# A change to a kernel

A Trainium2 kernel in raw Bass. Each change is traced through the code before it is run; then its result is given, and at the end why.

## The inputs

From the reference program:

~~~python
D_MODEL = 1024
BATCH = 1
SEQ = 256
DEPTH = 2
CHUNK = 64
Q_BLOCK = 128
NORM_EPS = 1e-6
DA_HEADS = 4
DA_DK = 64
DA_DV = 2 * DA_DK
HG_HEADS = 4
HG_DK = 128
HG_DV = 128
ML_HEADS = 4
ML_DK = 128
ML_DV = 128
ML_CONV = 4
N_BRANCH = 3
BRANCH_W = 512
D_FF = 2816
N_EXPERTS = 8
TOP_K = 2
N_DENSE = (DEPTH + 1) // 2
N_MOE = DEPTH // 2
A_QK = DA_HEADS * DA_DK
COLS = (('a_q1', A_QK), ('a_q2', A_QK), ('a_k1', A_QK), ('a_k2', A_QK),
        ('a_v', DA_HEADS * DA_DV),
        ('b_q', HG_HEADS * HG_DK), ('b_f', HG_HEADS * HG_DK),
        ('b_i', HG_HEADS * HG_DV), ('b_g', HG_HEADS * HG_DV),
        ('c_qk', 2 * ML_HEADS * ML_DK), ('c_v', ML_HEADS * ML_DV),
        ('c_o', ML_HEADS * ML_DV), ('c_i', ML_HEADS), ('c_f', ML_HEADS),
        ('gate', N_BRANCH * D_MODEL))
COL_NAMES = tuple(n for n, _ in COLS)
COL_OFFSETS = tuple(int(v) for v in np.cumsum([s for _, s in COLS])[:-1])
D_IN = sum(s for _, s in COLS)
HEAD_DIM = 64
BLOCK = 128
def setup_inputs(seed=0):
    out = dict(first_inputs(seed))
    for name, value in second_inputs(seed + 1).items():
        if name != "x":
            out[name + "_2"] = value
    return out
def setup_inputs(seed=0):
    import zlib
    import numpy as np
    out = dict(_drawn_inputs(seed))
    spreads = {}
    factors = {'norm1_w': 4.677,
     'norm2_w': 2.999,
     'c_conv_b': 6.889,
     'a_qnorm_w': 8.0,
     'a_knorm_w': 7.431,
     'a_lambda_q1': 4.753,
     'a_lambda_k1': 4.701,
     'a_lambda_q2': 5.926,
     'a_lambda_k2': 5.13,
     'a_subln_w': 8.0,
     'b_lb_logits': 3.675,
     'b_gnorm_w': 8.0,
     'c_igate_b': 64.0,
     'c_norm_w': 8.0,
     'moe_router_b': 6.972,
     'norm_g_2': 8.0,
     'fox_q_norm_2': 8.0,
     'fox_k_norm_2': 8.0,
     'dsw_q_norm_2': 8.0,
     'dsw_k_norm_2': 8.0}
    for name, (base, spread) in spreads.items():
        noise = np.random.default_rng([zlib.crc32(name.encode()), seed]).standard_normal(out[name].shape)
        drawn = base * np.exp(spread * noise) if base else spread * noise
        out[name] = __import__('jax').numpy.asarray(drawn.astype(out[name].dtype))
    for name, factor in factors.items():
        out[name] = (out[name] * factor).astype(out[name].dtype)
    return out
~~~

## The kernel

This version passes the check below. Parts that the changes do not touch are left out, as marked.

~~~python
import math
from contextlib import ExitStack, contextmanager
import numpy as np
import concourse.bass as bass
from concourse import mybir
F32 = mybir.dt.float32
I32 = mybir.dt.int32
ACT = mybir.ActivationFunctionType
ALU = mybir.AluOpType
X = mybir.AxisListType.X
P = 128
D = 1024
KC = D // P
T = 2
S = T * P
DEPTH = 2
UNIT = 2048
UC = UNIT // KC
RING = 11
RING_MIX = 7
RING_DSW = 6
WC = 2 * UC
KH = KC // 2
D_FF = 2816
FG = D_FF // UC
NE = 8
EXPERT_UNITS = 3 * FG
CAP = 96
# ... lines 29 to 37 left out
NEG = -1e30
HEADS = 4
# ... lines 40 to 45 left out
LEAD = (1, 4, 6)
# ... lines 47 to 56 left out
DSW_BLOCKS = ((0, 1), (3, 2))
DSW_WIDE = 4
SUMMED = ("act", "dve", "act", "act", "dve", "dve", "act")
# ... lines 60 to 65 left out
SHIFTED = ("n10", "n20", "n11", "n21")
# ... lines 67 to 69 left out
def dsw_units(q):
    first = summed_units(*DSW_BLOCKS[0]) if q else [(kh, b) for b in DSW_BLOCKS[0] for kh in range(2)]
# ... lines 72 to 90 left out
FFN_PARTS = [([(0, j) for j in range(20, 24)] + [(1, j) for j in range(24)])[(3 * g + 1) * (g > 0):3 * g + 4]
             for g in range(FG - 1)]
def stream_plan():
    def mixer(l):
        first = [("lead" if j in LEAD else "mod", l, j) for j in range(8)] if l == 0 else []
        pairs = [(name, l, j + o) for j in range(8) for name, o in (("b", 0), ("part", 8))[:2 - l]]
        parts = [("gate", 0, 8), ("branch", 0, 2)]
# ... lines 98 to 102 left out
    def ffn(name, e):
# ... lines 104 to 109 left out
    before = mixer(0) + ffn("f", 0) + mixer(1)
    experts = [u for e in range(NE) for u in ffn("m", e)]
    after = [("fox", 0, 4 * q + j) for q in range(QUADS) for j in FOX_ORDER] + [("foxo", 0, j) for j in range(4)]
    after += [("dsw", 0, 10 * q + j) for q in range(QUADS) for j in range(10)] + [("dswo", 0, j) for j in range(4)]
    return before, experts, after
def ring_plan():
    before, experts, after = stream_plan()
    experts = experts * (1 + len(PASSES))
    fills, last, out = [0] * RING, [None] * RING, []
    at, freed, order = 0, {"part": 0, "": 0}, list(range(RING_MIX))
    for name, l, j in before + experts + after:
        in_ffn = name[:2] in ("w1", "w2", "w3") or (name == "part" and (l == 1 or j >= 20))
        n = RING if in_ffn else RING_DSW if name[:3] == "dsw" else RING_MIX
        if out and n != kind:
            order, at = sorted(range(min(n, RING_MIX)), key=lambda s: last[s][0]), 0
# ... lines 125 to 135 left out
class Count:
    def __init__(self, sem):
        self.sem, self.n, self.turn = sem, 0, 0
    def more(self, n=1):
        self.n += n
        return self.sem, self.n + self.turn
    def at(self, n):
# ... lines 143 to 151 left out
            assert c.n - start[c] == n, (c.sem, c.n - start[c], n)
            c.turn, c.n = 0, start[c] + n * times
def two_blocks(nc, stream, cols_d, rows_d, bgate_d, x_d, pos_d, out_d, stop=None):
    n_before, n_experts, n_after = (len(u) for u in stream_plan())
# ... lines 156 to 161 stand in the diff
    parts_at = {p: n for n, p in enumerate(parts_order)}
    parts_by = {g: [(l, j // 4) for l, j in (FFN_PARTS[g - 2] if g >= 2 else []) if j % 4 == 3] for g in range(FG)}
    ctx = ExitStack()
    with ctx:
# ... lines 166 to 169 left out
        ring = sb("ring", P, RING, UNIT)
        W = ring[:, RING_MIX:RING, :].rearrange("p a b -> p (a b)")
        x = sb("x_rows", P, T, D)
        hT = sb("hT", P, KC, S)
        RW = 2560
        RA = sb("RA", P, T, RW)
        RB = sb("RB", P, T, RW)
        YT = sb("YT", P, 3, HEADS, S)
# ... lines 178 to 193 left out
        cond = sb("cond", P, KC)
# ... lines 195 to 227 left out
        ps = ctx.enter_context(nc.psum_tensor("ps", [P, 8, 512], F32))
        PART = [part_sum[:, :], QT2[:, 2048:3072]]
# ... lines 230 to 240 left out
        landed = [sem(f"landed{s}") for s in range(RING)]
        unit_done = sem("unit_done")
# ... lines 243 to 282 left out
        def bank_of(eng, key, turn=None):
            bank, s, v = full[key]
            eng.wait_ge(s, v if turn is None else turn * gain[s] + v)
            return bank
# ... lines 287 to 295 left out
        B_E, B_KP, B_B, B_Q, B_QP, B_K = (heads_T(a) for a in (0, 1024, 2048, 3072, 4096, 5632))
# ... lines 297 to 315 left out
        D_QT = [a.rearrange("p (v s) -> p v s", v=12) for a in (W[:, 0:3072], QT2[:, :])]
        OG = YT[:, :, :, :].rearrange("p b h s -> p (b h s)")[:, 0:T * D].rearrange("p (t d) -> p t d", t=T)
        S_TOP = part_sum[:, :].rearrange("p (i k s) -> p i k s", i=2, k=KH)
        S_LOW = YT[:, 2, :, :].rearrange("p h s -> p (h s)").rearrange("p (i k s) -> p i k s", i=2, k=KH)
# ... lines 320 to 327 stand in the diff
        def unit_k(s, k):
            return ring[:, s, k % KH * WC:(k % KH + 1) * WC]
        def unit_half(s, i):
            return by_k(ring[:, s, i * 2 * WC:(i + 1) * 2 * WC])
        gate_h = RA[:, 0, 0:1024].rearrange("p (n c) -> p n c", n=2)
        actT = RA[:, 1, 0:1024].rearrange("p (n k s) -> p n k s", n=2, k=2)
# ... lines 334 to 340 stand in the diff
        pick = flatY[:, 2 * D:2 * D + S].rearrange("p (t s) -> p t s", t=T)
        back = flatY[:, 2 * D + S:2 * D + 2 * S].rearrange("p (t s) -> p t s", t=T)
        pairs = [part_sum[:, 128 * i:128 * (i + 1)].rearrange("p (t i e) -> p t i e", t=T, i=NE) for i in range(2)]
        route = lambda o, n: small[:, o:o + T * n].rearrange("p (t e) -> p t e", t=T)
# ... lines 345 to 350 left out
        def _(pe):
# ... lines 352 to 354 left out
            from_dve, from_act = Count(dve_gave_pe), Count(act_gave_pe)
            freed = {}
            state = {"unit": 0, "U": 0, "T": 0, "S": 0}
            def free(bank):
                if bank in freed:
                    c, n = freed[bank]
                    pe.wait_ge(*c.at(n))
            def taken_by(who, banks, key, parts=1):
                c = took[who]
                for i in range(parts):
                    c.more()
                    ticket[key, i] = (who, c.n)
                for b in banks:
                    freed[b] = (c, c.n)
                ticket[key] = (who, c.n)
            def need(key):
                who, n = ticket[key]
                pe.wait_ge(*took[who].at(n))
# ... lines 373 to 380 left out
            def landed_unit(turn=None, base_fill=None):
                u = state["unit"]
                state["unit"] += 1
                s, fill, _ = plan[u]
                if turn is None:
                    pe.wait_ge(landed[s], 16 * fill)
                else:
                    pe.wait_ge(landed[s], turn * (16 * 3) + 16 * fill)
                return s
            def skip_unit():
                state["unit"] += 1
            def rows_unit(who, key, turn=None, tiles=T, lhs=None):
# ... lines 393 to 399 left out
                m.then_inc(unit_done, 1)
# ... lines 401 to 410 left out
            def columns_unit(who, key):
                s = landed_unit()
                b = next_bank("U")
                for c in range(2):
                    m = columns(s, b, c, 0, T)
                m.then_inc(unit_done, 1)
                unit_full(who, [b], key)
# ... lines 418 to 434 left out
            def lead_units(tag, units, by_columns=False, order=(0, 1)):
# ... lines 436 to 440 left out
                at = [(landed_unit(), next_bank("U")) for _ in units]
                for t in order:
                    if t == order[1]:
                        norm_turn(tag, t)
                    for i, ((s, b), (who, key)) in enumerate(zip(at, units)):
# ... lines 446 to 450 left out
                        if t == order[1]:
                            m.then_inc(unit_done, 1)
                            unit_full(who, [b], key)
            def unit_full(who, banks, key):
                done.more()
                full[key] = (banks[0], unit_done, done.n)
                taken_by(who, banks, key)
            def finish(m, who, banks, key, parts=1, later=False):
                c, sem_ = (for_dve, burst_for_dve) if who == "dve" else (for_act, burst_for_act)
                for m_ in m if isinstance(m, list) else [m]:
                    c.more()
                    m_.then_inc(sem_, 1)
                full[key] = (banks[0], sem_, c.n)
                if not later:
                    taken_by(who, banks, key, parts)
# ... lines 466 to 470 left out
            def norm_turn(tag, t):
                pe.wait_ge(*from_dve.more())
                ticket[tag, "rows", t] = from_dve.n
                for g in range(2):
                    transposes("act" if g and tag in SHIFTED else "dve", (tag, t, g),
                               [RB[:, t, (4 * g + i) * P:(4 * g + i + 1) * P] for i in range(4)],
                               parts=4 if tag in SHIFTED else 1)
            def mod_spread(l, part):
                pe.wait_ge(part_done, len(LEAD) + 4 * parts_at[l, part] + 4)
                acc = PART[parts_at[l, part] % 2]
                if part in (2, 5):
                    for i in range(2):
                        b = next_bank("T")
                        m = pe.matmul(ps[:, b, :], ones[:, :], acc[:, 512 * i:512 * (i + 1)],
                                      start=True, stop=True)
                        finish(m, "dve", [b], ("modp", l, part, i))
                else:
                    b = next_bank("T")
                    for i in range(8):
                        ms = [pe.matmul(ps[o:o + 64, b, i:i + 1], acc[:, i * P + o:i * P + o + 64], ones[:, 0:1],
                                        start=True, stop=True) for o in (0, 64)]
                    finish(ms, "dve", [b], ("modp", l, part, 0))
# ... lines 493 to 499 left out
            def mod(l, units):
                for j in units:
# ... lines 502 to 511 left out
                    m.then_inc(unit_done, 1)
                    unit_full("dve", [b], ("mod", l, j))
            def diff_attention(l):
# ... lines 515 to 551 left out
                else:
# ... lines 553 to 557 left out
                    m.then_inc(unit_done, 1)
# ... lines 559 to 579 left out
            def hgrn(l):
                Qb, Kb, Qp, Kp, att, attx = B_Q, B_K, B_QP, B_KP, B_ATT, B_ATTX
                columns_unit("act", ("c", l, 0))
                for n in range(len(LEVELS) + 1):
# ... lines 584 to 596 left out
                    for i, (t, h) in enumerate(ATT):
                        at = {1: [(h % 2, 0, 1)], 2: [(j, j, j + 1) for j in (0, 2)]}.get(
# ... lines 599 to 633 left out
            def mlstm(l):
# ... lines 635 to 637 left out
                pe.wait_ge(*from_act.more())
# ... lines 639 to 650 left out
                pe.wait_ge(*from_act.more())
# ... lines 652 to 657 left out
                for h in range(HEADS):
# ... lines 659 to 661 left out
                    if h % 2:
                        m.then_inc(unit_done, 1)
# ... lines 664 to 672 left out
            def merge(l, br):
                need(("yT", l, br, T - 1))
                for j in range(2):
# ... lines 676 to 681 left out
                    m.then_inc(unit_done, 1)
                    unit_full("dve", [b, b + 1], ("branch", l, br, j))
            def project(tag, src_ready, then=None):
# ... lines 685 to 689 left out
                at = []
                for t in range(T):
                    need((tag, t, 1))
                    for j in range(4):
# ... lines 694 to 704 left out
                        if t:
                            m.then_inc(unit_done, 1)
# ... lines 707 to 763 left out
            def back_to_tokens():
                for n in range(2):
                    pe.wait_ge(*from_dve.more())
                    for t in range(T):
                        b = (6, 0)[t] + n
                        free(b)
                        m = pe.matmul(ps[:, b, :], back[0:CAP, t, :], slot_rows[0:CAP, n * 512:(n + 1) * 512],
# ... lines 771 to 782 stand in the diff
                            for k in range(2):
                                m = pe.matmul(ps[:, 4 + 2 * t + n, :], actT[:, g % 2, k, t * P:(t + 1) * P],
                                              ring[:, s, k * D + n * 512:k * D + n * 512 + 512],
                                              start=g == 0 and k == 0, stop=g == FG - 1 and k == 1)
                    if only == [0]:
                        return m
                    m.then_inc(unit_done, 1)
                    done.more()
                    full["y", l, 1] = (4, unit_done, done.n)
                for g in range(FG):
# ... lines 793 to 810 stand in the diff
                        mod_spread(*part)
                    m = down(g, s1, [0])
                    for_dve.more()
                    m.then_inc(burst_for_dve, 1)
                    full["y", l, 0] = (4, burst_for_dve, for_dve.n)
                    taken_by("dve", [4, 5], ("y", l, 0))
# ... lines 817 to 820 left out
            def expert_unit(who, key, turn):
                s = landed_unit(turn)
                b = next_bank("U")
                for c in range(2):
                    for k in range(KC):
                        for j in range(2):
# ... lines 827 to 829 left out
                            if c and k == KC - 1:
                                m.then_inc(unit_done, 1)
# ... lines 832 to 835 left out
            def expert_down(l, g, turn):
# ... lines 837 to 850 left out
                for g_, s_ in kept:
                    for k in range(2):
                        for j in range(4):
                            m = pe.matmul(ps[32 * j:32 * (j + 1), 5, 0:256], actT_e[:, g_ % 3, k, WIDE:CAP],
                                          ring[:, s_, k * D + 256 * j:k * D + 256 * (j + 1)], **flags(g_, k))
                            if k and g_ == g:
                                m.then_inc(unit_done, 1)
# ... lines 858 to 875 left out
            def ffn(l):
# ... lines 877 to 939 left out
            sums = Count(sums_made)
            def summed_product(key, i):
# ... lines 942 to 946 left out
                s11, _, s22, s21 = (u[0] for u in units)
                b = next_bank("U")
                if i in (0, 1):
                    s, fill, _ = units[0 if i == 0 else 3]
                    pe.wait_ge(landed[s], 16 * fill)
                in_place = key[0] != "dsw"
                if i in ((2, 3, 6) if in_place else (2, 4, 6)):
                    pe.wait_ge(*sums.more())
                left = {0: lambda k: hT[:, k, 0:P], 1: lambda k: hT[:, KH + k, 0:P], 6: lambda k: hT[:, KH + k, P:S]}
                side = {2: 1, 3: 0, 4: 2, 5: 3}
# ... lines 957 to 967 left out
                if i in (UNIT_ENDS_IN_PLACE if in_place else UNIT_ENDS):
                    m.then_inc(unit_done, 1)
# ... lines 970 to 972 left out
            def wide_half(key, t, kh, last):
# ... lines 974 to 982 left out
                if last:
                    m.then_inc(unit_done, 1)
# ... lines 985 to 990 left out
            def attention(groups, tag, name, steps, qk, val, turn, then=None):
# ... lines 992 to 1027 left out
                def half(qd, j, t):
# ... lines 1029 to 1033 left out
                    if t == T - 1:
                        m.then_inc(unit_done, 1)
# ... lines 1036 to 1048 left out
                def out_part(t, halves_, ks):
                    while len(at) < 4:
                        at.append(landed_unit())
                    for i in halves_:
                        b = i if t else 5 + 2 * i
                        for k in ks:
# ... lines 1055 to 1059 left out
                            if t == 0 and k == 3:
                                m.then_inc(unit_done, 1)
# ... lines 1062 to 1066 left out
                        else:
                            m.then_inc(unit_done, 1)
# ... lines 1069 to 1226 left out
        def _(sp):
# ... lines 1228 to 1254 left out
            def expert_loads(base):
                with sp.Fori(0, NE - 1) as i:
                    for k in range(EXPERT_UNITS):
                        s = plan[base + RING + k][0]
                        sp.wait_ge(unit_done, i * EXPERT_INCS + plan[base + RING + k][2][2])
                        sp.dma_start(ring[:, s, :],
                                     stream[bass.ds(i * EXPERT_UNITS + (n_before + RING + k), 1), :, :]
                                     .squeeze(0)).then_inc(landed[s], 16)
                for k in range((NE - 1) * EXPERT_UNITS + RING, n_experts):
                    load(base + k, n_before + k)
            if units > n_before:
# ... lines 1266 to 1273 left out
                with sp.Else():
                    for s in range(RING):
                        sp.sem_inc(landed[s], 16 * (extra // RING))
# ... lines 1277 to 1287 left out
            def link(ins):
                n[0] += 1
                ins.then_inc(pool_step, 1)
                pool.wait_ge(pool_step, n[0])
# ... lines 1292 to 1370 left out
        def _(act):
# ... lines 1372 to 1374 left out
            def link(ins, c=step):
                ins.then_inc(c.sem, 1)
                act.wait_ge(*c.more())
            def fn(out, in_, func, **kw):
                return nc.scalar.activation(out, in_, func, **kw)
            def taken(key):
                who, n = ticket[key]
                act.wait_ge({"dve": dve_took, "act": act_took}[who], n)
            def rows_out(key, dst, func=ACT.Copy, turn=None):
                b = bank_of(act, key, turn)
                tiles = dst.shape[1]
                link(fn(dst, ps[:, b, 0:tiles * UC].rearrange("p (t c) -> p t c", t=tiles), func), took)
# ... lines 1387 to 1422 left out
            def angles():
                act.wait_ge(*from_dve.more())
                link(fn(sinr[:, :, :], sinr[:, :, :], ACT.Sin))
                link(fn(cosr[:, :, :], cosr[:, :, :], ACT.Sin), gave_dve)
            def diff_attention(l):
# ... lines 1428 to 1436 left out
                for n, (t, h) in enumerate(ATT):
# ... lines 1438 to 1445 left out
                    dst = ((B_B, B_Q)[n // 2][:, 2 * (n % 2):2 * (n % 2) + 2, :] if n < 4
# ... lines 1447 to 1524 left out
            def mixer(l):
# ... lines 1526 to 1557 left out
                    store_rows(1)
                norm_out(f"n2{l}", 1, A2_l[l], modc_l[l][:, 24:32])
                if l == 1:
                    link(fn(junk_a[:, 0:1], eps[:, 0:1], ACT.Exp))
            def store_rows(t):
# ... lines 1563 to 1571 stand in the diff
                norm_out("n11", 0, A1_l[1], modc_l[1][:, 0:8])
                norm_sum(1)
            def expert(l, turn=None):
                for g in range(FG):
                    b = bank_of(act, ("w1", l, g), turn)
                    link(fn(gate_e[:, g % 2, :, :], ps[:, b, 0:2 * CAP].rearrange("p (k s) -> p k s", k=2), ACT.Silu),
# ... lines 1578 to 1584 left out
            def ffn(l):
# ... lines 1586 to 1629 left out
            def gate_silu(qd):
                a = (RA, RB)[qd % 2][:, :, 9 * UC:10 * UC]
                fn(a, a, ACT.Silu).then_inc(gate_made, 1)
            def attention(groups, tag, name, steps, turned):
# ... lines 1634 to 1644 left out
                def exps(qd, n):
                    t, _ = heads_at(qd)[n]
# ... lines 1647 to 1747 left out
        def _(dve):
            step, took = Count(dve_step), Count(dve_took)
            gave_pe, gave_act = Count(dve_gave_pe), Count(dve_gave_act)
            from_act = Count(act_gave_dve)
            part = Count(part_done)
            v = nc.vector
            def link(ins, c=step):
                ins.then_inc(c.sem, 1)
                dve.wait_ge(*c.more())
            def taken(key, turn=None):
                _, n = ticket[key]
                dve.wait_ge(act_took, n if turn is None else turn * gain[act_took] + n)
            def tt(out, a, b, op, c=step):
                link(v.tensor_tensor(out, a, b, op), c)
            def ts(out, a, s1, s2, op0, op1=None, c=step):
                if op1 is None:
                    link(v.tensor_scalar(out, a, s1, None, op0), c)
                else:
                    link(v.tensor_scalar(out, a, s1, s2, op0, op1), c)
            def stt(out, a, s_, b, op0, op1, c=step):
                link(v.scalar_tensor_tensor(out, a, s_, b, op0, op1), c)
            def view(b, n, w=P):
                return ps[:, b, 0:n * w].rearrange("p (n s) -> p n s", n=n)
            def mean_for_root(a, n):
                ts(a, a, 1.0 / n, EPS, ALU.mult, ALU.add, c=gave_act)
            def root_inverted(a):
                dve.wait_ge(*from_act.more())
# ... lines 1775 to 1794 left out
            def constants():
# ... lines 1796 to 1802 left out
                dve.wait_ge(*from_act.more())
# ... lines 1804 to 1809 left out
                dve.wait_ge(*from_act.more())
# ... lines 1811 to 1813 left out
            def angles():
                for g, r in enumerate(DILATIONS):
                    link(v.tensor_scalar(idx2[:, :], idx[:, :], r - 1, None, ALU.bitwise_and))
                    ts(dmask[:, g, :], idx2[:, :], 0.0, NEG, ALU.is_gt, ALU.mult)
                    tt(dmask[:, g, :], dmask[:, g, :], causal[:, :], ALU.add)
                tt(dmask[:, 0, 0:P], dmask[:, 0, 0:P], causalT[:, :], ALU.add)
                link(v.memset(qc66[:, :], 1.0))
                ts(qc66[0:64, 0:1], col("foxq")[0:64, :], 0.125, None, ALU.mult)
                link(v.tensor_copy(qc66[0:64, 1:2], col("foxk")[0:64, :]))
                inv = (np.float32(500000.0) ** (-np.arange(0, 16, 2, dtype=np.float32) / np.float32(16)))
                posf, turns_ = small[:, 16:18], cosr[:, :, :]
                link(v.tensor_copy(posf, posi[:, :]))
                for j in range(ROT):
                    ts(sinr[:, :, j:j + 1], posf.unsqueeze(2), float(inv[j]), None, ALU.mult)
                two_pi = 2 * math.pi
                c1 = 6.28125
                c2 = float(np.float32(int((two_pi - c1) * 2 ** 20) / 2 ** 20))
                c3 = two_pi - c1 - c2
                ts(turns_, sinr[:, :, :], 1 / two_pi, None, ALU.mult)
                ts(turns_, turns_, 12582912.0, None, ALU.add)
                ts(turns_, turns_, -12582912.0, None, ALU.add)
                for c_ in (c1, c2, c3):
                    stt(sinr[:, :, :], turns_, -c_, sinr[:, :, :], ALU.mult, ALU.add)
                ts(cosr[:, :, :], sinr[:, :, :], math.pi / 2, None, ALU.add)
                w = small[:, 20:36].rearrange("p (t j) -> p t j", t=T)
                ts(w, cosr[:, :, :], math.pi, -two_pi, ALU.is_gt, ALU.mult)
                tt(cosr[:, :, :], cosr[:, :, :], w, ALU.add)
                ts(cosr[:, :, :], cosr[:, :, :], 3.1415925, -3.1415925, ALU.min, ALU.max)
                ts(sinr[:, :, :], sinr[:, :, :], 3.1415925, -3.1415925, ALU.min, ALU.max, c=gave_act)
            def mod(l, units):
# ... lines 1844 to 1861 left out
            def lead_part(i):
                row_product(lead_at[LEAD[i]], LEADS[:, i, :])
            def mod_part(l, j):
                n = parts_at[l, j // 4]
# ... lines 1866 to 1872 stand in the diff
                for k in range(KC):
                    w = ring[:, s, k * UC:(k + 1) * UC]
                    if k == 0:
                        ts(acc, w, cond[:, 0:1], None, ALU.mult)
                    else:
                        stt(acc, w, cond[:, k:k + 1], acc, ALU.mult, ALU.add, c=part if k == KC - 1 else step)
            def mod_spread(l, p):
                if p in (2, 5):
                    dve.wait_ge(bgate_in, 16 * DEPTH)
                    for i in range(2):
                        b = bank_of(dve, ("modp", l, p, i))
                        g = gates_l[l][:, p // 3, 512 * i:512 * (i + 1)]
                        tt(g, ps[:, b, :], g, ALU.add, c=took)
                else:
                    b = bank_of(dve, ("modp", l, p, 0))
                    link(v.tensor_copy(modc_l[l][:, 8 * p:8 * p + 8], ps[:, b, 0:8]), took)
# ... lines 1889 to 1913 left out
            def added(key, i, a, first):
                at = bank_of(dve, (key, i))
                taken((key, first))
                tt(a, ps[:, at, :], a, ALU.add, c=took)
            def diff_attention(l):
# ... lines 1919 to 1962 left out
                def weights(n):
                    nk = (ATT[n][0] + 1) * P
                    i, E = 2 * (n % 2), A_E[n % 2]
                    dve.wait_ge(*from_act.more())
# ... lines 1967 to 2002 left out
            def forgets(l):
                link(v.memset(B_ATT, 0.0))
                dve.wait_ge(*from_act.more())
# ... lines 2006 to 2014 left out
            def hgrn(l):
                if l > 0:
                    dve.wait_ge(*from_act.more())
# ... lines 2018 to 2037 left out
                for i, m in enumerate(LEVELS):
                    dve.wait_ge(*from_act.more())
# ... lines 2040 to 2065 left out
                dve.wait_ge(*from_act.more())
# ... lines 2067 to 2075 left out
            def mlstm(l):
# ... lines 2077 to 2092 left out
                dve.wait_ge(*from_act.more())
# ... lines 2094 to 2125 left out
                for h in range(HEADS):
                    dve.wait_ge(*from_act.more())
# ... lines 2128 to 2135 left out
            def merge(l, br):
                tmp = W[:, 0:1024].rearrange("p (t c) -> p t c", t=T)
                if br in (0, 2):
                    dve.wait_ge(*from_act.more())
                for j in range(2):
# ... lines 2141 to 2143 left out
                    dst = out if br == 0 else tmp
# ... lines 2145 to 2184 left out
            def mixer(l):
                if l == 0:
                    dve.wait_ge(cols_in, 16)
                    dve.wait_ge(*from_act.more())
# ... lines 2189 to 2211 left out
                merge(l, 1)
                merge(l, 2)
                v.memset(junk[:, 0:1], 0.0).then_inc(work_free, 1)
                if l == 0:
# ... lines 2216 to 2234 stand in the diff
                        picks(pos_all, w_all, e + 1)
                    if e == 0 and g == 1:
                        pair_rows_known()
                    if (turn is not None or (e is not None and e < NE - 1)) and g == 3:
                        token_of_slots(l, turn)
                    if turn is not None and g == FG - 3:
                        turn_tokens(token_rows_in[l - 1], turn * 16 + 16)
                    if e is not None and e < NE - 1 and g == FG - 3:
                        turn_tokens(token_rows_in[0], 16 * (e + 1))
                    if e == NE - 1:
                        if g == 1:
                            for t in range(T):
                                ts(back[0:CAP, t, :], iotaf[0:CAP, :], slot_token[0:CAP, t:t + 1], None, ALU.is_equal)
                        if g in (FG - 2, FG - 1):
                            i = g - FG + 2
# ... lines 2250 to 2260 stand in the diff
                    ts(pick[:, t, :], iotaf[:, :], pos[:, t, e:e + 1], None, ALU.is_equal,
                       c=gave_pe if t else step)
            def token_of_slots(l, turn):
                b = bank_of(dve, ("tok", l), turn)
# ... lines 2265 to 2268 left out
                v.memset(junk[:, 0:1], 0.0).then_inc(token_known[0 if turn is None else l - 1], 1)
# ... lines 2270 to 2274 left out
            def turn_tokens(landed_, n):
# ... lines 2276 to 2281 left out
                dve.wait_ge(*step.at(step.n))
# ... lines 2283 to 2296 left out
            def experts(l):
# ... lines 2298 to 2304 left out
                with turns(dve, NE, {c: gain[c.sem] for c in (took, step, gave_pe, gave_act)}) as i:
# ... lines 2306 to 2317 left out
            def main_experts():
# ... lines 2319 to 2331 left out
                for t in range(T):
                    at = bank_of(dve, ("back", t))
# ... lines 2334 to 2336 left out
            def pair_rows_known():
# ... lines 2338 to 2341 left out
                at = route(416, NE)
# ... lines 2343 to 2354 left out
                for i in range(2):
                    is_it = route(432, NE)
                    ts(is_it, cnt, float(i), None, ALU.is_equal)
                    tt(is_it, is_it, chosen, ALU.mult)
                    tt(is_it, is_it, at, ALU.mult)
                    link(v.tensor_reduce(mx, is_it, X, ALU.add))
                    link(v.tensor_copy(pair_row[:, i, :], mx))
# ... lines 2362 to 2368 stand in the diff
                        y = ps[:, 4 + 2 * t:6 + 2 * t, :].rearrange("p a b -> p (a b)")
                        tt(RB[:, t, 0:D], y, gates_l[0][:, 1, :], ALU.mult, c=took)
                        tt(x[:, t, :], x[:, t, :], RB[:, t, 0:D], ALU.add, c=gave_act)
                        norm_rows(t)
# ... lines 2373 to 2390 left out
                dve.wait_ge(*from_act.more())
# ... lines 2392 to 2419 left out
            sums = Count(sums_made)
            def token_sums(place):
                a11, a12, a21, a22 = (hT[:, KH * k:KH * (k + 1), t * P:(t + 1) * P] for t in range(T) for k in range(2))
                s = S_OF[place]
                tt(s[0], a21, a22, ALU.add)
                tt(s[1], s[0], a11, ALU.subtract)
                tt(s[2], a11, a21, ALU.subtract)
                tt(s[3], a12, s[1], ALU.subtract)
            def first_sums_in_place(key):
                units = ticket["units", key]
                for s, fill, _ in units[0:3]:
                    dve.wait_ge(landed[s], 16 * fill)
# ... lines 2432 to 2436 left out
            def next_sum_in_place(key):
                s11, _, s22 = (u[0] for u in ticket["units", key][0:3])
# ... lines 2439 to 2441 left out
            def first_sum(key, before):
                units = ticket["units", key]
                for s, fill, _ in units[0:2]:
                    dve.wait_ge(landed[s], 16 * fill)
# ... lines 2446 to 2449 left out
            def next_sums(key):
                (s12, _, _), (s22, fill, _) = ticket["units", key][1:3]
                dve.wait_ge(landed[s22], 16 * fill)
# ... lines 2453 to 2456 left out
            def last_sum(key, t2=D_T2):
                s, fill, _ = ticket["units", key][3]
                dve.wait_ge(landed[s], 16 * fill)
# ... lines 2460 to 2462 left out
            def summed_in(qd, g, i):
                key = ("dsw", qd, g)
                ha, hb = DSW_BLOCKS[g]
                t, b, first = {1: (0, ha, 0), 4: (1, hb, 3), 5: (0, hb, 2)}[i]
                at = bank_of(dve, (key, i))
# ... lines 2468 to 2530 left out
            def fox():
# ... lines 2532 to 2587 left out
                dve.wait_ge(*from_act.more())
# ... lines 2589 to 2594 left out
            def dsw():
# ... lines 2596 to 2621 left out
                def items(qd, n):
                    first, second = ("dsw", qd, 0), ("dsw", qd, 1)
# ... lines 2624 to 2646 left out
                dve.wait_ge(unit_done, spare_free)
# ... lines 2648 to 2671 left out
def unit_of(w, c0, n=UC):
    k = w.shape[0] // P
    return w[:, c0:c0 + n].reshape(k, P, n).transpose(1, 0, 2).reshape(P, k * n)
def columns(a):
    return np.asarray(a).reshape(-1, P).T
def lay_out(inp):
    before, experts, after = stream_plan()
    units = before + experts + after
    stream = np.empty((len(units), P, UNIT), np.float32)
    w_in, w_branch, w_out, w_mod = inp["w_in"], inp["w_branch"], inp["w_out"], inp["w_mod"]
    starts = {n: [c for lo, hi in spans for c in range(lo, hi, UC)]
              for n, spans in (("a", W_IN_A), ("b", W_IN_B), ("c", W_IN_C))}
# ... lines 2684 to 2690 stand in the diff
            stream[u] = unit_of(w_in[l][kh * KH * P:(kh + 1) * KH * P], b * WC, WC)
        elif name in starts:
            stream[u] = unit_of(w_in[l], starts[name][j])
        elif name == "gate" and l == SET_LAYER and j >= 8:
            kh, b = summed_units(0, 1)[j - 8]
# ... lines 2696 to 2710 left out
        elif name == "dsw":
            kh, b = dsw_units(j // 10)[j % 10]
# ... lines 2713 to 2729 left out
        for name, key in (("aq", "a_qnorm_w"), ("ak", "a_knorm_w")):
            put(name, np.concatenate([inp[key][l]] * 2)[:, None], l)
        for name, key in (("subln", "a_subln_w"), ("gnorm", "b_gnorm_w"), ("cnorm", "c_norm_w"),
                          ("ib", "c_igate_b"), ("fb", "c_fgate_b")):
# ... lines 2734 to 2761 left out
~~~

## The check

Each version is built for the chip and then run in the instruction-level simulator with its race detector on. The run must end, and the outputs must be finite and agree with the reference within bounds. A version can fail by a data race, a semaphore race, a deadlock, NaN or inf, wrong values, a read of memory that it has not written, or a refusal by the build. The simulator fills memory that was never written with NaN and refuses most reads of bytes that still belong to an earlier tile. The race detector takes semaphore waits and drains, with what follows from them, as order. Queue order serves between TensorE's matmuls and transposes, except in the row-tile case below; on another engine it does not order a compute instruction's write after an earlier compute instruction's read, whatever the distance. It also counts as data races, when nothing orders them, two engines on one PSUM bank and 32-partition quadrant, reads included; two matmuls from different row tiles of one tiling mode into one bank and quadrant; and two Pool instructions in which different Q7 cores both read or both write the same 16 partitions, the cores being counted from each operand's start partition. A wait on an engine's compute instruction covers its earlier compute instructions. Most reads of SBUF or PSUM bytes last written under another tensor's name are refused, padding included.

## Change 1, to the kernel above

~~~diff
--- before.py
+++ after.py
@@ -156,6 +156,7 @@
     plan, spare_free = ring_plan()
     names = stream_plan()[0]
     part_units = {(l, j): u for u, (name, l, j) in enumerate(names) if name == "part"}
+    ffn_at = {(name[:2], g): u for u, (name, _, g) in enumerate(names) if name in ("w1f", "w3f")}
     lead_at = {j: u for u, (name, l, j) in enumerate(names) if name == "lead"}
     n_parts = len(part_units) + len(LEAD)
     parts_order = list(dict.fromkeys((l, j // 4) for l, j in part_units))
@@ -320,8 +321,18 @@
         S_MIX = QT2[:, 2048:3072].rearrange("p (i k s) -> p i k s", i=2, k=KH)
         S_OF = {"dsw": [S_TOP[:, 0], S_TOP[:, 1], S_LOW[:, 0], S_LOW[:, 1]],
                 "mix": [S_TOP[:, 0], S_TOP[:, 1], S_MIX[:, 0], S_MIX[:, 1]]}
+        flatY = YT[:, :, :, :].rearrange("p b h s -> p (b h s)")
+        def by_f(a):
+            return a.rearrange("p (k c) -> p k c", k=KH)
+        def block_of(s, kh, c):
+            return ring[:, s, kh * KH * UC:(kh + 1) * KH * UC].rearrange("p (k c) -> p k c", k=KH)[:, :, c * P:(c + 1) * P]
         def by_k(a):
             return a.rearrange("p (k c) -> p k c", c=WC)
+        S_FFN = flatY[:, 0:2048].rearrange("p (i k s) -> p i k s", i=4, k=KH)
+        S_OF["ffn"] = [S_FFN[:, i] for i in range(4)]
+        F_UP = flatY[:, 2048:3072].rearrange("p (n c) -> p n c", n=2)
+        F_T = {name: [by_f(R[:, i // 2, 1024 + i % 2 * WC:1024 + (i % 2 + 1) * WC]) for i in range(4)]
+               for name, R in (("w1", RA), ("w3", RB))}
         D_T1 = [by_k(ring[:, RING_DSW, i * 2 * WC:(i + 1) * 2 * WC]) for i in range(2)]
         D_T2 = [by_k(gates_row[:, 1, :]), by_k(early[:, 0:2 * WC])]
         M_T2 = [by_k(gates_row[:, i, :]) for i in range(2)]
@@ -334,7 +345,6 @@
         pair_rows = [[RB[:, t, 1024 * i:1024 * (i + 1)] for t in range(T)] for i in range(2)]
         gate_e = RA[:, 0, 1024:1024 + 4 * CAP].rearrange("p (n k s) -> p n k s", n=2, k=2)
         actT_e = RA[:, 1, 1024:1024 + 6 * CAP].rearrange("p (n k s) -> p n k s", n=3, k=2)
-        flatY = YT[:, :, :, :].rearrange("p b h s -> p (b h s)")
         slot_rows = flatY[:, 0:D]
         token_rows = flatY[:, D:2 * D]
         turned = RA[:, 0, 1536:1536 + KC * CAP].rearrange("p (k s) -> p k s", k=KC)
@@ -771,12 +781,28 @@
                                       start=True, stop=True)
                         if n:
                             finish(m, "dve", [b - 1, b], ("back", t))
+            def column_product(key, s, b0, i):
+                b = b0 + (i in (1, 3, 5))
+                free(b)
+                if i == 2:
+                    pe.wait_ge(*sums.more())
+                w = {0: block_of(s, 0, 0), 1: block_of(s, 1, 0), 2: F_T[key[0][:2]][1], 3: F_T[key[0][:2]][2],
+                     4: F_T[key[0][:2]][0], 5: block_of(s, 1, 1), 6: F_T[key[0][:2]][3]}[i]
+                side = {2: 1, 3: 0, 4: 2, 5: 3}
+                for k in range(KH):
+                    rhs = (S_OF["ffn"][side[i]][:, k, :] if i in side else
+                           hT[:, k + KH * (i > 0), (i == 6) * P:(i == 6) * P + P])
+                    m = pe.matmul(ps[:, b, 0:P], w[:, k, :], rhs, start=k == 0 and i in (0, 1, 3),
+                                  stop=k == KH - 1, skip_group_check=i not in (0, 1, 3))
+                if i == 5:
+                    m.then_inc(unit_done, 1)
+                    unit_full(SUMMED[i], [b], (key, i))
+                else:
+                    finish(m, SUMMED[i], [b], (key, i))
             def swiglu(l):
-                def down(g, s=None, only=None):
-                    if s is None:
-                        s = landed_unit()
+                def down(g, s, only):
                     need(("w3", l, g))
-                    for t in range(T) if only is None else only:
+                    for t in only:
                         for n in range(2):
                             if g == 0:
                                 free(4 + 2 * t + n)
@@ -793,18 +819,21 @@
                     if g == 0:
                         lead_units(f"n2{l}", [("act", ("w1", l, 0)), ("dve", ("w3", l, 0))], True)
                         continue
-                    columns_unit("act", ("w1", l, g))
-                    columns_unit("dve", ("w3", l, g))
-                    if g < FG - 1:
-                        down(g - 1)
-                        for _ in FFN_PARTS[g - 1]:
-                            skip_unit()
-                        for part in parts_by[g]:
-                            mod_spread(*part)
-                        continue
+                    at = [(name, landed_unit()) for name in ("w1", "w3")]
+                    for i in range(len(SUMMED)):
+                        for n, (name, s) in enumerate(at):
+                            column_product((name + "p", l, g), s, 2 * n, i)
+                    taken_by("act", [], ("w1", l, g))
+                    taken_by("dve", [], ("w3", l, g))
                     s0 = landed_unit()
                     for _ in FFN_PARTS[g - 1]:
                         skip_unit()
+                    if g < FG - 1:
+                        down(g - 1, s0, [0])
+                        for part in parts_by[g]:
+                            mod_spread(*part)
+                        down(g - 1, s0, [1])
+                        continue
                     s1 = landed_unit()
                     down(g - 1, s0, [0])
                     for part in parts_by[g]:
@@ -1563,9 +1592,15 @@
                 act.wait_ge(dve_gave_pe, ticket["n21", "rows", t])
                 act.dma_start(tokens_d[t * P:(t + 1) * P, :], RB[:, t, 0:D]).then_inc(rows_stored, 16)
             def swiglu(l):
-                for g in range(FG):
-                    rows_out(("w1", l, g), gate_h[:, g % 2, :].rearrange("p (t c) -> p t c", t=T), ACT.Silu)
-                    if g == 1:
+                rows_out(("w1", l, 0), gate_h[:, 0, :].rearrange("p (t c) -> p t c", t=T), ACT.Silu)
+                for g in range(1, FG):
+                    for i, t, c in ((0, 0, 0), (2, 0, 1), (3, 1, 1), (6, 1, 0)):
+                        for name, dst in (("w1", gate_h), ("w3", F_UP)):
+                            b = bank_of(act, ((name + "p", l, g), i))
+                            link(fn(dst[:, g % 2, c * S + t * P:c * S + (t + 1) * P], ps[:, b, 0:P], ACT.Copy), took)
+                    taken((("w1p", l, g), 5))
+                    link(fn(gate_h[:, g % 2, :], gate_h[:, g % 2, :], ACT.Silu), took)
+                    if g == 2:
                         angles()
                 root_table()
                 norm_sum(0)
@@ -1866,7 +1901,15 @@
                 if j % 4 == 0 and n >= 2:
                     of = parts_order[n - 2]
                     bank_of(dve, ("modp", *of, int(of[1] in (2, 5))))
-                row_product(part_units[l, j], PART[n % 2][:, (j % 4) * UC:(j % 4 + 1) * UC])
+                s, fill, _ = plan[part_units[l, j]]
+                dve.wait_ge(landed[s], 16 * fill)
+                for i in range(2):
+                    k = j % 4 * 2 + i
+                    w = ring[:, s, i * D:(i + 1) * D]
+                    if k == 0:
+                        ts(PART[n % 2], w, cond[:, 0:1], None, ALU.mult)
+                    else:
+                        stt(PART[n % 2], w, cond[:, k:k + 1], PART[n % 2], ALU.mult, ALU.add, c=part if i else step)
             def row_product(u, acc):
                 s, fill, _ = plan[u]
                 dve.wait_ge(landed[s], 16 * fill)
@@ -2216,19 +2259,59 @@
                     mod_spread(0, 4)
                 mod_bias(l, 24, A2_l[l], "n2")
                 project(f"m{l}o", f"n2{l}", A2_l[l], modc_l[l][:, 24:32], gates_l[l][:, 0, :])
-            def hidden(l, turn=None, dense=False, e=None):
+            def swiglu(l):
+                def added(name, g, i, t, c, first):
+                    key = (name + "p", l, g)
+                    b = bank_of(dve, (key, i))
+                    taken((key, first))
+                    a = (gate_h if name == "w1" else F_UP)[:, g % 2, c * S + t * P:c * S + (t + 1) * P]
+                    tt(a, ps[:, b, 0:P], a, ALU.add, c=took)
+                def column_sums(name, g):
+                    s, fill, _ = plan[ffn_at[name, g]]
+                    dve.wait_ge(landed[s], 16 * fill)
+                    if g > 1:
+                        bank_of(dve, ((name + "p", l, g - 1), 6))
+                    t3, t2, t1, t4 = F_T[name]
+                    tt(t3, block_of(s, 1, 1), block_of(s, 0, 1), ALU.subtract)
+                    tt(t2, t3, block_of(s, 0, 0), ALU.add)
+                    tt(t1, block_of(s, 1, 1), t2, ALU.subtract)
+                    tt(t4, block_of(s, 1, 0), t2, ALU.subtract, c=sums)
+                def hidden_of(g):
+                    taken(("w1", l, g))
+                    up = view(bank_of(dve, ("w3", l, g)), 2, S) if g == 0 else F_UP[:, g % 2, :].rearrange("p (k s) -> p k s", k=2)
+                    tt(actT[:, g % 2, :, :], up, gate_h[:, g % 2, :].rearrange("p (k s) -> p k s", k=2), ALU.mult, c=took)
+                taken((f"n2{l}", 1, 1))
+                token_sums("ffn")
+                for name in ("w1", "w3"):
+                    column_sums(name, 1)
+                hidden_of(0)
+                for g in range(1, FG):
+                    parts = FFN_PARTS[g - 1]
+                    for name in ("w1", "w3"):
+                        added(name, g, 1, 0, 0, 0)
+                    if g > 1:
+                        for p in parts[:1]:
+                            mod_part(*p)
+                    for i, t, c, first in ((4, 1, 1, 3), (5, 0, 1, 2)):
+                        for name in ("w1", "w3"):
+                            added(name, g, i, t, c, first)
+                    if g < FG - 1:
+                        for name in ("w1", "w3"):
+                            column_sums(name, g + 1)
+                    if g == 3:
+                        dve.wait_ge(*from_act.more())
+                    hidden_of(g)
+                    for p in parts_by[g]:
+                        mod_spread(*p)
+                    if g == 1:
+                        angles()
+                    for p in parts[int(g > 1):]:
+                        mod_part(*p)
+            def hidden(l, turn=None, e=None):
                 for g in range(FG):
                     taken(("w1", l, g), turn)
                     b = bank_of(dve, ("w3", l, g), turn)
-                    if dense:
-                        tt(actT[:, g % 2, :, :], view(b, 2, S), gate_h[:, g % 2, :].rearrange("p (k s) -> p k s", k=2),
-                           ALU.mult, c=took)
-                    else:
-                        tt(actT_e[:, g % 3, :, :], view(b, 2, CAP), gate_e[:, g % 2, :, :], ALU.mult, c=took)
-                    if dense and g == 0:
-                        angles()
-                    if dense and g == 1:
-                        dve.wait_ge(*from_act.more())
+                    tt(actT_e[:, g % 3, :, :], view(b, 2, CAP), gate_e[:, g % 2, :, :], ALU.mult, c=took)
                     if turn is not None and g == 0:
                         picks(pos9, w9, 1)
                     if e is not None and e < NE - 1 and g == 0:
@@ -2250,11 +2333,6 @@
                             for t in range(T):
                                 dve.wait_ge(pair_in[2 * i + t], 16)
                                 tt(x[:, t, :], x[:, t, :], pair_rows[i][t], ALU.add)
-                    if dense and g >= 1:
-                        for p in FFN_PARTS[g - 1]:
-                            mod_part(*p)
-                        for p in parts_by[g]:
-                            mod_spread(*p)
             def picks(pos, w, e):
                 link(v.tensor_copy(tokw[:, :, 1:2], w[:, :, e:e + 1]))
                 for t in range(T):
@@ -2362,7 +2440,7 @@
                 v.memset(junk[:, 0:1], 0.0).then_inc(pairs_known, 1)
             def ffn(l):
                 if l == 0:
-                    hidden(l, dense=True)
+                    swiglu(l)
                     mod_bias(1, 0, A1_l[1], "n1")
                     for t in range(T):
                         bank_of(dve, ("y", l, t))
@@ -2684,7 +2762,9 @@
     ffns = {"f": [inp[n] for n in ("ffn_w1", "ffn_w3", "ffn_w2")],
             "m": [inp[n][0] for n in ("moe_w1", "moe_w3", "moe_w2")]}
     for u, (name, l, j) in enumerate(units):
-        if name in ("mod", "part", "lead"):
+        if name == "part":
+            stream[u] = unit_of(w_mod[l][j % 4 * 2 * P:(j % 4 + 1) * 2 * P], j // 4 * D, D)
+        elif name in ("mod", "lead"):
             stream[u] = unit_of(w_mod[l], j * UC)
         elif name == "a" and l == SET_LAYER and j >= 2:
             kh, b = summed_units(1, 2)[j - 2]
~~~

### Trace

1. Hunks, in order.
- `ffn_at` maps ("w1"/"w3", g) to a stream index.
- New views: `S_FFN` = flatY[0:2048], `F_UP` = flatY[2048:3072], and `F_T` = columns 1024:2048 of both rows of RA (w1) and RB (w3). `flatY` moves up.
- `column_product` on banks 0,1 (w1) and 2,3 (w3). `down` takes explicit halves.
- PE `swiglu`: seven products per unit and g, then tickets, then down with `mod_spread` between its halves.
- ACT `swiglu`: eight copies and a Silu per g. `angles` moves to g == 2.
- DVE `mod_part` becomes row-blocked over 1024 columns.
- DVE gains `swiglu`; `hidden` loses its dense path. The host layout of "part" changes.

2. Is the algebra right? Write a(t,k) for tokens and b(k,c) for weights. `token_sums` gives S1=a21+a22, S2=S1-a11, S3=a11-a21, S4=a12-S2. `column_sums` gives t3=b22-b12, t2=t3+b11, t1=b22-t2=b12-b11, t4=b21-t2, stored as F_T[0..3].
- Bank b0: i=0 is a11·b11, i=2 adds S2·t2, i=4 adds S3·t3, i=6 adds a22·t4.
- Bank b0+1: i=1 is a12·b21. Then i=3 starts afresh with S1·t1, and i=5 adds S4·b22.
- Results: (t0,c0)=i0+i1. (t0,c1)=i2+i5. (t1,c1)=i3+i4. (t1,c0)=i6. These are the four Winograd outputs, with the negated T4 matched by an addition. The DVE tuples `(4, 1, 1, 3), (5, 0, 1, 2)` and ACT's `(0,0,0),(2,0,1),(3,1,1),(6,1,0)` name the same blocks.

3. Shapes. `block_of` takes 4·256 columns at kh*1024 and then 128 columns per k, as `unit_of` lays out k chunks of 256. Each F_T entry is 512 = 4·128. The stationary operand is 128×128, the moving one 128×128, and the output is ps[:, b, 0:128] in one bank. `S_FFN` is 4·4·128 = 2048, and F_UP ends at 3072, the whole of YT. RA and RB are 2560 wide.

4. Are the accumulation flags sound across mid-group reads? The start is set only for i in (0,1,3), and bits change only by TensorE writes (the Trainium skill, PSUM page). Nothing else enters banks 0–3 between i=0 and i=6, because `mod_spread` comes after the products. The synchronised mid-group reads leave the bits set, so i=2, 4, 6 and 5 add. Good.

5. Can PE write a bank still being read? `free(b)` precedes each product. Bank b0 passes i0(act)→i2(act)→i4(dve)→i6(act), and b0+1 passes i1(dve)→i3(act)→i5(dve). Each stage waits for the reader just before it, and the next g waits on i=6 and i=5. No collision.

6. Take counts. PE registers act takes i0,i0,i2,i2,i3,i3,i6,i6, then w1: nine. ACT issues eight copies and one Silu with `took`. PE registers dve takes 1,1,4,4,5,5, then w3, then the spreads. DVE issues `added` in that order, then `hidden_of`, then `mod_spread`. g=0 has one each. They agree.

7. `sums`: PE waits once per name at i == 2, for g=1..10: 20 waits. DVE calls `column_sums` twice for g=1 and twice in each of g=1..9: 20. The later summed products in mixer(1) continue from equal counts.

8. May DVE overwrite F_T while PE reads it? For g+1 it waits on `bank_of(dve, ((name + "p", l, g - 1), 6))`, the last product of the current g. That product needs `free(b0)`, the take of i=4, which DVE issues before this wait. No cycle. The values then reach PE through the sums wait at i=2.

9. Can the ring slot be refilled too soon? unit_done is raised at i == 5. The only later product, i=6, reads F_T and hT. DVE's ring reads precede the sums increment that PE awaited at i=2, so they precede i=5. One increment per unit remains, in the order w1, w3, w2.

10. Ring depth: does DVE wait for a unit that cannot land? A typical iteration has six units. w1(g+1) sits eleven after w3(g-1), and w3(g+1) sits eleven after w2(g-2), used in PE iteration g-1. Both are freed once DVE has seen i=5 of g. The early part in iteration g=2 is FFN index 12, whose slot held index 1, w3(0). No hang here. The body of `ring_plan` is partly left out; the stream order is taken from PE's consumption.

11. `hidden_of(g)` writes actT slot g%2, last read by down(g-2). DVE has waited for i=5 of g, later on PE than both halves of down(g-2). It reads gate_h after `taken(("w1", l, g))`, the Silu; that Silu waited `taken((("w1p", l, g), 5))`, which covers DVE's w1 additions. F_UP's ACT copies precede the Silu and are covered too.

12. gate_h and F_UP slots rewritten by ACT at g were read by hidden_of(g-2). PE's down(g-2) needed ("w3", l, g-2) before any product of g, and ACT awaits such a product. Ordered.

13. First writes of YT, RA and RB: `taken((f"n2{l}", 1, 1))` awaits ACT's last half of hT. ACT took it after PE's transposes, and PE had completed its merge and projection reads by then. hT's other half is DVE's own. Lines of `project` and of Pool work are left out; nothing printed holds those bytes this late.

14. Parts. The host stores rows (j%4)·256 onward, columns (j//4)·1024 onward, as [P, 2·1024]. DVE multiplies by cond[:, j%4*2+i] and accumulates, k=0 starting the sum. One `part` increment falls on i=1 per unit. The four units cover k=0..7, as the PE threshold of four expects. The lead and mod units keep the old layout, and the lead units keep `row_product`.

15. Moving one part early: does it meet a PART buffer still being read? FFN_PARTS has 4, then 3 each for indices 1..8, then none. Early group starts are (1,0) at g=2, which waits for the spread of (0,4), and (1,12) at g=6, which waits for (1,1), spread at g=5. At g=4 the start (1,8) is late, after the spread of (1,0). At g=8 the start (1,20) is late, after (1,3). All waits can be met, and other early parts write the opposite PART from the one being spread.

16. The first part of a group now writes all 1024 columns at once, where it wrote 256. In mixer(0) this touches QT2[2304:3072] earlier. Uses of QT2 there are left out, so only that stays unseen.

17. `angles`: DVE gives at the end of g=1, ACT takes after its g=2, and DVE awaits at g=3. One signal each way, no cycle. The down halves still add one unit_done and one done.more() per g.

18. Weighing: no printed line yields a fault. The riskiest new access is DVE rewriting F_T under PE, closed by the wait on product 6 of the previous g. Remaining doubt lies in the unprinted aliases of QT2, RA, RB and YT. The forecast is a pass.

Verdict before the run: it passes the check (chance of passing: 85 in 100).

### Result

The version passed the check. It also gave the right result on a Trainium2 chip.

## Why change 1 passed

A near version deadlocked:

~~~text
DeadlockException: Deadlock detected!
simulate(): machine quiescent with 42 timeline(s) still parked — deadlock:
  core 0 I-1569: parked on SemWait { wait: SyncWait { sync_type: semaphore, id: 114, ant_name: Some("dve_took"), wait_mode: sem_ge_imm, wait_value: Some(83), wait_reg: None }, receive_overhead_ns: 29 }
  core 0 I-15874: parked on SemWait { wait: SyncWait { sync_type: semaphore, id: 111, ant_name: Some("unit_done"), wait_mode: sem_ge_imm, wait_value: Some(52), wait_reg: None }, receive_overhead_ns: 0 }
[cut]
~~~

From that version to this one:

~~~diff
--- before.py
+++ after.py
@@ -787,6 +787,6 @@
                 if i == 2:
                     pe.wait_ge(*sums.more())
-                w = {0: block_of(s, 0, 0), 1: block_of(s, 1, 0), 2: F_T[key[0]][1], 3: F_T[key[0]][2],
-                     4: F_T[key[0]][0], 5: block_of(s, 1, 1), 6: F_T[key[0]][3]}[i]
+                w = {0: block_of(s, 0, 0), 1: block_of(s, 1, 0), 2: F_T[key[0][:2]][1], 3: F_T[key[0][:2]][2],
+                     4: F_T[key[0][:2]][0], 5: block_of(s, 1, 1), 6: F_T[key[0][:2]][3]}[i]
                 side = {2: 1, 3: 0, 4: 2, 5: 3}
                 for k in range(KH):
@@ -823,5 +823,5 @@
                     for i in range(len(SUMMED)):
                         for n, (name, s) in enumerate(at):
-                            column_product((name, l, g), s, 2 * n, i)
+                            column_product((name + "p", l, g), s, 2 * n, i)
                     taken_by("act", [], ("w1", l, g))
                     taken_by("dve", [], ("w3", l, g))
@@ -1597,7 +1597,7 @@
                     for i, t, c in ((0, 0, 0), (2, 0, 1), (3, 1, 1), (6, 1, 0)):
                         for name, dst in (("w1", gate_h), ("w3", F_UP)):
-                            b = bank_of(act, ((name, l, g), i))
+                            b = bank_of(act, ((name + "p", l, g), i))
                             link(fn(dst[:, g % 2, c * S + t * P:c * S + (t + 1) * P], ps[:, b, 0:P], ACT.Copy), took)
-                    taken((("w1", l, g), 5))
+                    taken((("w1p", l, g), 5))
                     link(fn(gate_h[:, g % 2, :], gate_h[:, g % 2, :], ACT.Silu), took)
                     if g == 2:
@@ -2262,5 +2262,5 @@
             def swiglu(l):
                 def added(name, g, i, t, c, first):
-                    key = (name, l, g)
+                    key = (name + "p", l, g)
                     b = bank_of(dve, (key, i))
                     taken((key, first))
@@ -2271,5 +2271,5 @@
                     dve.wait_ge(landed[s], 16 * fill)
                     if g > 1:
-                        bank_of(dve, ((name, l, g - 1), 6))
+                        bank_of(dve, ((name + "p", l, g - 1), 6))
                     t3, t2, t1, t4 = F_T[name]
                     tt(t3, block_of(s, 1, 1), block_of(s, 0, 1), ALU.subtract)
~~~

The easiest break is a ticket name. `taken_by` stores `ticket[key, i]` as well as `ticket[key]`, and the product tickets are keyed `(key, i)`. In the near version the products used `(name, l, g)`. So `taken_by("act", [], ("w1", l, g))`, which runs after the seven products are traced, replaced product 0's ticket with the Silu's count.

DVE's first `added(name, g, 1, 0, 0, 0)` executes `taken((key, first))`, and so waited for that Silu. The Silu sits behind ACT's wait for product 3 and behind `taken` on product 5. Product 3 in turn needs `free(b)`, DVE's take of product 1. That closes the cycle. For w3 the same overwrite put a dve count where DVE waits on `act_took`.

The message shows waits on `dve_took` 83, likely PE's `free` before product 3, and on `unit_done` 52, likely a ring load behind it. It names no engine for either. Here `name + "p"` keeps the product tickets apart from the unit tickets, and `key[0][:2]` still finds `F_T`. The deciding rule is in the code: one dictionary, with the last write before DVE is traced winning. The passing run on the chip is reported; the near version on a chip: not run.

The trace in hindsight. The forecast was right. Steps 2, 4, 5, 7 and 8 close the algebra, the banks, the 20 sums and the F_T reuse. Step 6 counts the takes correctly, nine on ACT, but never asks which ticket each `taken` looks up. Step 5's chain through product 1 holds only because `"p"` keeps product 0's ticket. That is the one real trap, and it went unnamed. Step 10 relied on the partly unprinted `ring_plan`, while steps 13 and 16 rested on left-out uses of YT, RA, RB and QT2. The pass settles those doubts for the simulator, and the chip run gave the right result.

To carry over. When a change adds sub-tickets keyed `(key, i)` beside a ticket for `key`, check what the registering helper writes implicitly (`ticket[key, i]` here), and follow each wait to the last write of its exact key, as well as matching the counts.
